# A change to a kernel

A Trainium2 kernel in raw Bass. Each change is traced through the code before it is run; then its result is given, and at the end why.

## The inputs

From the reference program:

~~~python
D_MODEL = 1024
BATCH = 1
SEQ = 256
DEPTH = 2
EPS = 1e-6
ROPE_THETA = 10000.0
NEG_INF = -1e30
D_FF = 2816
N_BRANCH = 3
MIX_WIDTH = 512
MLA_HEADS = 8
MLA_Q_RANK = 256
MLA_KV_RANK = 128
MLA_NOPE = 64
MLA_ROPE = 32
MLA_V = 64
MLA_QK = MLA_NOPE + MLA_ROPE
ATTN_BLOCK_Q = 128
GDN_HEADS = 4
GDN_DK = 128
GDN_DV = 128
GDN_CONV = 4
GDN_CHUNK = 64
MOBA_HEADS = 8
MOBA_DH = 64
MOBA_BLOCK = 256
MOBA_TOPK = 3
MOBA_QCHUNK = 64
IN_SPLITS = (
    MLA_Q_RANK,
    MLA_KV_RANK,
    MLA_ROPE,
    GDN_HEADS * GDN_DK,
    GDN_HEADS * GDN_DK,
    GDN_HEADS * GDN_DV,
    GDN_HEADS,
    GDN_HEADS,
    GDN_HEADS * GDN_DV,
    3 * MOBA_HEADS * MOBA_DH,
    N_BRANCH * D_MODEL,
)
D_IN = sum(IN_SPLITS)
SC_GROUPS = 8
SC_WIDTH = 512
SC_WIDTH_CONV = 3
CF_GROUPS = 8
CF_WIDTH = 512
CF_WIDTH_CONV = 31
EV_IN = 3 * SC_WIDTH + 2 * CF_WIDTH
EV_OUT_IN = SC_WIDTH + CF_WIDTH
LRU_HEADS = 8
LRU_WIDTH = 512
LRU_BLOCK = LRU_WIDTH // LRU_HEADS
LRU_CONV = 4
LRU_C = 8.0
def setup_inputs(seed=0):
    out = dict(first_inputs(seed))
    for name, value in second_inputs(seed + 1).items():
        if name != "x":
            out[name + "_2"] = value
    return out
def setup_inputs(seed=0):
    import zlib
    import numpy as np
    out = dict(_drawn_inputs(seed))
    spreads = {}
    factors = {'ffa_norm': 2.938,
     'mla_cq_norm': 8.0,
     'mla_ckv_norm': 8.0,
     'mla_q_norm': 8.0,
     'mla_k_norm': 8.0,
     'gdn_out_norm': 4.845,
     'moba_q_norm': 8.0,
     'moba_k_norm': 8.0,
     'ffb_norm': 3.761,
     'ev_cf_conv_b_2': 20.542,
     'ev_cf_ln_g_2': 21.388,
     'ev_cf_ln_b_2': 64.0,
     'od_lru_conv_b_2': 200.0,
     'od_lru_ba_2': 200.0,
     'od_lru_bx_2': 200.0,
     'od_q_norm_g_2': 143.672,
     'od_k_norm_g_2': 154.743,
     'ffn_conv_b_2': 64.0,
     'mix_norm_g_2': 2.86,
     'ffn_norm_g_2': 8.0,
     'od_lru_wa_2': 47.504,
     'od_lru_wx_2': 29.104,
     'od_lru_lam_2': 48.304,
     'od_lru_conv_w_2': 8.0}
    for name, (base, spread) in spreads.items():
        noise = np.random.default_rng([zlib.crc32(name.encode()), seed]).standard_normal(out[name].shape)
        drawn = base * np.exp(spread * noise) if base else spread * noise
        out[name] = jnp.asarray(drawn.astype(out[name].dtype))
    for name, factor in factors.items():
        out[name] = (out[name] * factor).astype(out[name].dtype)
    return out
~~~

## The kernel

This version passes the check below. Parts that the changes do not touch are left out, as marked.

~~~python
from contextlib import ExitStack
import numpy as np
import concourse.bass as bass
from concourse import mybir
F32 = mybir.dt.float32
F32R = mybir.dt.float32r
ACT = mybir.ActivationFunctionType
ALU = mybir.AluOpType
AX = mybir.AxisListType
PART = 128
TOK = 256
TT = TOK // PART
# ... lines 13 to 19 left out
UC = 1024
RAW = 3
SLOTS = 6
AHEAD = SLOTS - 1
# ... lines 24 to 28 left out
GH, GD, GK = 4, 128, 4
# ... lines 30 to 36 left out
DW = DG * DH * DD
# ... lines 38 to 40 left out
DIL_BANK = (6, 2, 0, 6, 6)
# ... lines 42 to 78 left out
def order():
# ... lines 80 to 83 left out
    def group(key, count, first=0):
        return [AT[key] + first + i for i in range(count)]
# ... lines 86 to 108 left out
    take("dil_in", [u for g in DIL_ORDER for u in group("dil_in", 4 if g < 4 else 2, 4 * g)])
# ... lines 110 to 113 left out
DIL_ORDER = (2, 1, 0, 3, 4)
# ... lines 115 to 122 left out
HALVED, N_HALVED = columns(
# ... lines 124 to 126 left out
WHOLE, N_WHOLE = columns(
# ... lines 128 to 135 left out
LATE, N_LATE = columns([("dneg", 9 * 128), ("wa", 512), ("wx", 512)])
# ... lines 137 to 176 left out
        self.sem, self.steps, self.done = sem, {s: n for n, s in enumerate(steps)}, 0
# ... lines 178 to 198 left out
def build(nc, stream, params, consts, late_in, x_in, out):
    with ExitStack() as ctx:
        def sb(name, shape, dt=F32):
            return ctx.enter_context(nc.sbuf_tensor(name, shape, dt))
        def sem(name):
            return ctx.enter_context(nc.semaphore(name))
        raw = sb("raw", [PART, RAW, UC])
        w_hi = sb("w_hi", [PART, SLOTS, UC], F32R)
        w_lo = sb("w_lo", [PART, SLOTS, UC], F32R)
# ... lines 208 to 210 left out
        a_hi, a_lo = a_both[:, :, 0, :], a_both[:, :, 1, :]
        par = sb("par", [PART, N_HALVED + N_WHOLE])
        con = sb("con", [PART, N_CONST])
        ones = sb("ones", [PART, PART])
        nhalf = sb("nhalf", [PART, 64])
        sc = sb("sc", [PART, 512])
# ... lines 217 to 219 left out
        ps = ctx.enter_context(nc.psum_tensor("ps", [PART, 8, 512], F32))
# ... lines 221 to 225 left out
        hi_ready, split_ready, unit_used = sem("hi_ready"), sem("split_ready"), sem("unit_used")
# ... lines 227 to 237 left out
        dve_chain, act_chain, pool_chain = sem("dve_chain"), sem("act_chain"), sem("pool_chain")
# ... lines 239 to 244 left out
        pe_ev = [Events(sem("pe_step"), PE_STEPS)]
        dve_ev = [Events(sem("dve_step"), DVE_STEPS)]
        act_ev = [Events(sem("act_step"), ACT_STEPS)]
        pool_ev = [Events(sem("pool_step"), POOL_STEPS)]
        PE, DV, AC, PO = pe_ev[0], dve_ev[0], act_ev[0], pool_ev[0]
        PE2, DV2 = Events(sem("pe_step2"), PE2_STEPS), Events(sem("dve_step2"), DVE2_STEPS)
        AC2, PO2 = Events(sem("act_step2"), ACT2_STEPS), Events(sem("pool_step2"), POOL2_STEPS)
        late_loaded, loop_chain2 = sem("late_loaded"), sem("loop_chain2")
        taps_loaded, taps_set = sem("taps_loaded"), sem("taps_set")
        u_stored, u_spread = [sem(f"u_stored{i}") for i in range(2)], [sem(f"u_spread{i}") for i in range(2)]
        ev_scaled = sem("ev_scaled")
        cf_th, sc_copy, pair_read, b_read = sem("cf_th"), sem("sc_copy"), sem("pair_read"), sem("b_read")
        part_read = sem("part_read")
        lru_copy, dil_copy = sem("lru_copy"), sem("dil_copy")
        d_scores, d_nmax, d_exp, d_p = sem("d_scores"), sem("d_nmax"), sem("d_exp"), sem("d_p")
        d_ptps, d_pt, d_o, d_hi, d_lo = sem("d_ptps"), sem("d_pt"), sem("d_o"), sem("d_hi"), sem("d_lo")
        def before(t):
            return t - sum(n < t for n in FFN_NORMS)
        def wide_tiles(F):
            return (FT - 3) * (F // FT) + F % FT - 1
        def gate_at(l, i):
            return POS["gates", l] + i if i < EARLY_GATES else POS["late_gates", l] + i - EARLY_GATES
        def fill_at(l, fill):
            kind, i = fill
            return gate_at(l, i) if kind == "g" else POS["branch_gdn", l] + i
        def pair_stats(p):
            return [sc[:, 448 + 16 * p + 4 * i:452 + 16 * p + 4 * i] for i in range(4)]
        def half(name, i=0, n=1):
            lo, _ = HALVED[name]
            return par[:, lo + i:lo + i + n]
        def whole(name, i=0, n=1):
            lo, _ = WHOLE[name]
# ... lines 277 to 281 left out
        def bank(b, lo=0, hi=512):
            return ps[:, b, lo:hi]
# ... lines 284 to 321 left out
        hrow = [slice(0, 64), slice(64, 128)]
# ... lines 323 to 373 left out
        qkv = reg(3088, TT, 3 * DW)
# ... lines 375 to 377 left out
        dil = {"k": qkv[:, :, DW:2 * DW], "q": qkv[:, :, 0:DW]}
# ... lines 379 to 387 left out
        def _(sp):
# ... lines 389 to 394 left out
            def load(u):
                sp.wait_ge(split_ready, u - RAW + 1)
# ... lines 397 to 403 left out
            def load_ffn(n0):
# ... lines 405 to 408 left out
                with sp.Fori(0, FT - 4) as r:
                    for i, shift in enumerate((1, 1, -2)):
                        u = n0 + 4 + i
                        sp.wait_ge(split_ready, 3 * r + u - RAW + 1)
# ... lines 413 to 437 left out
        def _(act):
# ... lines 439 to 443 left out
            def split(u, j=0):
                if u >= UNITS:
                    return
                act.wait_ge(raw_loaded[u % RAW], 16 * (u // RAW + 1 + 2 * j))
                if u >= SLOTS:
                    act.wait_ge(unit_used, u - SLOTS + 1 + 6 * j)
                nc.scalar.activation(w_hi[:, u % SLOTS, :], raw[:, u % RAW, :], ACT.Copy).then_inc(hi_ready, 1)
# ... lines 451 to 454 left out
            def mix_norm(l, t):
                for c in range(KC):
                    act.wait_ge(turned, 8 * (t - 1) + pair_of(c))
                    nc.scalar.activation(a_hi[:, 12 + c, :], turned_at(c, MIX_TURN), ACT.Copy, scale=whole(("mix", l), c)).then_inc(xg_hi, 1)
# ... lines 459 to 461 left out
                for c in range(KC):
                    act.wait_ge(xg_ready, 8 * l + pair_of(c))
                    nc.scalar.activation(tmp[:, c, :], turned_at(c, MIX_TURN), ACT.Copy, scale=whole(("mix", l), c)).then_inc(xg_copied, 1)
# ... lines 465 to 468 left out
            def ffn_norm(t, gain):
                if t == 0:
# ... lines 471 to 474 left out
                    nc.scalar.activation(sc[:, 0:1], ones[:, 0:1], ACT.Copy)
                    split(0)
                    act.wait_ge(gain_loaded, 16)
                    for c in range(KC):
                        act.wait_ge(x_loaded[c // 2], 16)
                        nc.scalar.activation(a_hi[:, c, :], x_feat[:, c, :], ACT.Copy, scale=whole(gain, c)).then_inc(h_hi_ready, 1)
# ... lines 481 to 487 left out
                for c in range(KC):
                    act.wait_ge(turned, 8 * (t - 1) + pair_of(c))
                    nc.scalar.activation(a_hi[:, c, :], turned_at(c, TURN), ACT.Copy, scale=whole(gain, c)).then_inc(h_hi_ready, 1)
# ... lines 491 to 497 left out
            def gating(F, p, j=0):
                act.wait_ge(gs_ready, F + 1 + 2 * j)
                nc.scalar.activation(th2[:, p, :], gus[:, p, 0:TOK], ACT.Tanh, scale=0.5).then_inc(gate_act, 1)
            def low_half(p, u_end, j=0):
                act.wait_ge(unit_used, u_end + 6 * j)
                nc.scalar.activation(glo, ps[:, 4 + 2 * p:6 + 2 * p, TOK:512], ACT.Copy).then_inc(lo_copied, 1)
            def gu_high(F, p, used, j=0):
                act.wait_ge(gu_ready, F + 1 + 2 * j)
                if used:
                    act.wait_ge(unit_used, used + 6 * j)
# ... lines 508 to 554 left out
            def gate_tile(l, i):
                act.wait_ge(unit_used, gate_at(l, i) + 1)
                nc.scalar.activation(gates[:, i, :], bank(6 + i % 2, 0, TOK), ACT.Tanh, scale=0.5).then_inc(gate_evac, 1)
            def exp_scores(g, scale, rs=None):
                p = g % 2
                by = (lambda e, tt: scale) if rs is None else (lambda e, tt: rs[:, 8 * tt + 2 * (g % 4) + e:8 * tt + 2 * (g % 4) + e + 1])
                neg, sums, _, _ = pair_stats(p)
                act.wait_ge(nmax_ready, g + 1)
                for e in range(2):
                    nc.scalar.activation(Pb[p][:, e, 0:128], bank(e, 0, 128), ACT.Exp, bias=neg[:, e:e + 1], scale=by(e, 0),
                                         accum_out=sums[:, e:e + 1])
                    i = nc.scalar.activation(Pb[p][:, e, 128:384], bank(e, 128, 384), ACT.Exp, bias=neg[:, 2 + e:3 + e],
                                             scale=by(e, 1), accum_out=sums[:, 2 + e:3 + e])
# ... lines 568 to 574 left out
            def attention(l, kind, chunk, scale, rs=None):
                n0 = 8 * l + 4 * kind
                for j in range(4):
# ... lines 578 to 586 left out
                    if j < 3:
                        exp_scores(n0 + j + 1, scale, rs)
# ... lines 589 to 595 left out
            def mixer(l):
# ... lines 597 to 599 left out
                act.wait_ge(unit_used, POS["small", l] + 4)
                act.wait_ge(rs_ready, 3 * l + 2)
                for j in range(TT):
                    i = nc.scalar.activation(small[:, j, :], bank(j, 0, SMALL), ACT.Copy, scale=sc[:, 4 + j:5 + j])
                i.then_inc(*AC.sig(l, "sm"))
                act.wait_ge(*AC.at(l, "sm"))
                nc.scalar.activation(sc[:, 40:48].rearrange("p (a b) -> p a b", b=4), small[:, :, 416:420], ACT.Tanh, scale=0.5)
# ... lines 607 to 609 left out
                nc.scalar.activation(sc[:, 64:72], sc[:, 48:56], ACT.Exp, scale=-1.0).then_inc(*AC.sig(l, "spe"))
# ... lines 611 to 613 left out
                act.wait_ge(unit_used, POS["moba_q", l] + 4)
                for j in range(TT):
                    i = nc.scalar.activation(mqkv[:, j, :], bank(4 + j), ACT.Copy, scale=sc[:, 4 + j:5 + j])
# ... lines 617 to 620 left out
                for p in range(6):
                    u = POS["gdn", l] + 2 * p
                    split(u + AHEAD); split(u + 1 + AHEAD)
                    act.wait_ge(unit_used, u + 2)
                    nc.scalar.activation(cb[:, 2 * p:2 * p + 2, 3:], bank((2 + p) % 6).rearrange("p (a b) -> p a b", b=TOK), ACT.Copy)
                    for q in range(2):
                        c = 2 * p + q
                        i = nc.scalar.activation(y[:, c, :], bank((2 + p) % 6, q * TOK, (q + 1) * TOK), ACT.Copy,
                                                 scale=half(("gconv", l), GK * c + GK - 1))
# ... lines 630 to 632 left out
                    if p == 1:
                        act.wait_ge(*PO.at(l, "crs"))
                        for j in range(TT):
                            nc.scalar.activation(cn[:, j, 0:QR], small[:, j, 0:QR], ACT.Copy, scale=sc[:, 228 + j:229 + j])
                            i = nc.scalar.activation(cn[:, j, QR:384], small[:, j, QR:384], ACT.Copy, scale=sc[:, 230 + j:231 + j])
# ... lines 638 to 643 left out
                def moba_copy(g):
                    act.wait_ge(unit_used, POS["moba", l] + 4 * g)
# ... lines 646 to 651 left out
                for f in range(3):
                    i = nc.scalar.activation(a_hi[:, 8 + f, :], bank(6 + f // 2, (f % 2) * TOK, (f % 2 + 1) * TOK), ACT.Copy,
                                             scale=whole(("cgain", l), f))
# ... lines 655 to 673 left out
                def z_tile(q):
                    act.wait_ge(unit_used, POS["z", l] + 2 * q + 2)
                    nc.scalar.activation(flat(zs[:, 2 * q:2 * q + 2, :]), bank(6 + q), ACT.Tanh, scale=0.5).then_inc(z_th, 1)
# ... lines 677 to 725 left out
                act.wait_ge(unit_used, u + 1)
                nc.scalar.activation(ksq, ps[:, 0:2, :], ACT.Square).then_inc(*AC.sig(l, "ksq"))
                split(u + 1 + AHEAD)
                act.wait_ge(unit_used, u + 2)
# ... lines 730 to 732 left out
                act.wait_ge(unit_used, u + 3)
# ... lines 734 to 743 left out
                for name, o, b, gain in turned:
# ... lines 745 to 755 left out
                    else:
                        nc.scalar.activation(o, v, ACT.Copy, scale=gain).then_inc(*AC.sig(l, name))
# ... lines 758 to 768 left out
            def current_tap(F, p, j=0):
# ... lines 770 to 773 left out
                nc.scalar.activation(gh2[:, p, :], gus[:, p, 0:TOK], ACT.Identity, scale=w, bias=b).then_inc(conv_in, 1)
            def even():
# ... lines 776 to 781 left out
                for i, units in enumerate(EV_SPLITS):
# ... lines 783 to 787 left out
                    nc.scalar.activation(lnth[:, i, :], ev_pair[i % 2][:, TOK:512], ACT.Tanh, scale=0.5).then_inc(cf_th, 1)
                store_u(1)
                def conv_out(p):
                    act.wait_ge(*PE2.at(0, f"cf{p}"))
                    for i in (2 * p, 2 * p + 1):
                        e = nc.scalar.activation(cf[:, i, :], bank(2 + p, (i % 2) * TOK, (i % 2 + 1) * TOK), ACT.Identity,
                                                 scale=0.5, bias=whole("cfbias", i))
# ... lines 795 to 828 left out
            def odd():
# ... lines 830 to 835 left out
                nc.scalar.activation(sc[:, 292:296], sc[:, 288:292], ACT.Exp, scale=-1.0).then_inc(*AC2.sig(0, "spe"))
                act.wait_ge(lru_copy, 4)
                nc.scalar.activation(gin, lg, ACT.Square).then_inc(*AC2.sig(0, "lgsq"))
                d0 = POS["dil_in"]
                def dil_split(*units):
                    for i in units:
                        split(d0 + i + AHEAD)
                act.wait_ge(rs_ready, NORMS - 1)
                def dil_evac(i):
                    g, n = DIL_ORDER[i], 4 if i < 4 else 2
                    act.wait_ge(unit_used, d0 + 4 * i + n)
                    b, w = DIL_BANK[i], 128 * n
                    for j in range(TT):
                        e = nc.scalar.activation(qkv[:, j, 512 * g:512 * g + w], bank(b + j, 0, w), ACT.Copy, scale=sc[:, 4 + j:5 + j])
                    e.then_inc(dil_copy, 1)
                def squares(i, copied):
                    act.wait_ge(dil_copy, copied)
                    nc.scalar.activation(dsq[i], dil[i], ACT.Square).then_inc(*AC2.sig(0, i + "sq"))
                for o, b, bias, step in ((thr, 2, "lru_ba", "r"), (thi, 4, "lru_bx", "i")):
                    act.wait_ge(*PE2.at(0, step))
                    for i in range(4):
                        q = nc.scalar.activation(o[:, i, :], bank(b + i // 2, (i % 2) * TOK, (i % 2 + 1) * TOK), ACT.Tanh,
                                                 scale=0.5, bias=half(bias, i))
                    q.then_inc(*AC2.sig(0, step + "th"))
                dil_split(0)
                act.wait_ge(*DV2.at(0, "sp4"))
                act.wait_ge(*AC2.at(0, "rth"))
                for i in range(4):
                    k = sc[:, 296 + i:297 + i]
                    q = nc.scalar.activation(aa[:, i, :], thr[:, i, :], ACT.Exp, scale=k, bias=k)
                q.then_inc(*AC2.sig(0, "a"))
                dil_split(1)
                for i in range(4):
                    k = sc[:, 296 + i:297 + i]
                    q = nc.scalar.activation(tqb[:, i, :], thr[:, i, :], ACT.Tanh, scale=k, bias=k)
                q.then_inc(*AC2.sig(0, "tq"))
                dil_split(2)
                act.wait_ge(*DV2.at(0, "gin"))
                nc.scalar.activation(gin, gin, ACT.Tanh, scale=0.7978845608028654).then_inc(*AC2.sig(0, "gth"))
                dil_split(3)
                dil_evac(0)
                act.wait_ge(*DV2.at(0, "m2"))
                nc.scalar.activation(thr, thr, ACT.Sqrt).then_inc(*AC2.sig(0, "mult"))
                dil_split(4, 5, 6, 7)
                dil_evac(1)
                squares("k", 2)
                dil_split(8, 9, 10, 11)
                dil_evac(2)
                squares("q", 3)
                act.wait_ge(*PE2.at(0, "kT"))
                nc.scalar.activation(flat(kTd), ps[:, 3:6, :], ACT.Copy, scale=dgain).then_inc(*AC2.sig(0, "kT"))
                act.wait_ge(*PE2.at(0, "qT"))
                nc.scalar.activation(flat(qTd), ps[:, 0:3, :], ACT.Copy).then_inc(*AC2.sig(0, "qT"))
                dil_split(12)
                def d_exps(h):
                    p = h % 2
                    act.wait_ge(d_nmax, h + 1)
                    s = sc[:, 304 + 16 * p:320 + 16 * p]
                    for g in range(DG):
                        rs = [drs["q"][:, 12 * j + DH * g + h:12 * j + DH * g + h + 1] for j in range(TT)]
                        nc.scalar.activation(Pd[p][:, g, 0:128], bank(3 * p + g, 0, 128), ACT.Exp, bias=s[:, 0:1],
                                             scale=rs[0], accum_out=s[:, 2 + g:3 + g])
                        q = nc.scalar.activation(Pd[p][:, g, 128:384], bank(3 * p + g, 128, 384), ACT.Exp, bias=s[:, 1:2],
                                                 scale=rs[1], accum_out=s[:, 5 + g:6 + g])
                    q.then_inc(d_exp, 1)
                def od_split(k):
                    split(POS["od_out"] + k + AHEAD)
                dil_split(13)
                d_exps(0)
                dil_evac(3)
                d_exps(1)
                dil_split(14)
                d_turned(0)
                act.wait_ge(*DV2.at(0, "ylru"))
                nc.scalar.activation(a_hi[:, 8:12, :], thi, ACT.Copy).then_inc(*AC2.sig(0, "ylru_hi"))
                d_turned(1)
                dil_split(15)
                dil_evac(4)
                dil_split(16)
                d_exps(2)
                d_high(0)
                d_exps(3)
                d_turned(2)
                dil_split(17)
                od_split(0)
                d_turned(3)
                od_split(1)
# ... lines 923 to 955 left out
        def _(pool):
# ... lines 957 to 996 left out
            for j in range(TAP_STEP):
                r, m = slice(TAP_ROWS * j, TAP_ROWS * (j + 1)), len(range(j, CFK, TAP_STEP))
# ... lines 999 to 1002 left out
            for c in range(4):
                part = slice(n_taps // 4 * c, n_taps // 4 * (c + 1))
# ... lines 1005 to 1016 left out
        def _(dve):
# ... lines 1018 to 1027 left out
            V.memset(ones[:], 1.0).then_inc(consts_set, 1)
            def split(u, j=0):
                if u >= UNITS:
                    return
                dve.wait_ge(hi_ready, u + 1 + 6 * j)
                V.tensor_tensor(w_lo[:, u % SLOTS, :], raw[:, u % RAW, :], w_hi[:, u % SLOTS, :], ALU.subtract
                                ).then_inc(split_ready, 1)
            def update(t, units, factor, gain=None):
                for i in range(4):
                    if i < 3:
                        dve.wait_ge(bank_done, 3 * (t - 1) + i + 1)
                    else:
                        dve.wait_ge(unit_used, units)
# ... lines 1041 to 1044 left out
            def store(t, units):
                for c in range(KC):
                    if c < KC - 2:
                        dve.wait_ge(bank_done, 3 * (t - 1) + c // 2 + 1)
                    else:
                        dve.wait_ge(unit_used, units)
# ... lines 1051 to 1071 left out
            def gained_low(t, c, gain):
# ... lines 1073 to 1076 left out
                V.scalar_tensor_tensor(a_lo[:, c, :], turned_at(c, TURN) if t else x_feat[:, c, :], whole(gain, c), a_hi[:, c, :],
                                       ALU.mult, ALU.subtract).then_inc(h_ready, 1)
            def scaled_narrow(p, u_end):
                dve.wait_ge(unit_used, u_end)
# ... lines 1081 to 1086 left out
            def mixer_low(l, t, c):
                dve.wait_ge(xg_hi, 8 * l + pair_of(c))
                V.scalar_tensor_tensor(a_lo[:, 12 + c, :], turned_at(c, MIX_TURN), whole(("mix", l), c), a_hi[:, 12 + c, :], ALU.mult, ALU.subtract
                                       ).then_inc(xg_ready, 1)
            def mix_norm(l, t):
# ... lines 1092 to 1097 left out
                def low(c):
                    dve.wait_ge(h_hi_ready, 8 * t + c + 4)
                    V.tensor_tensor(a_lo[:, c:c + 4, :], tmp[:, c:c + 4, :], a_hi[:, c:c + 4, :], ALU.subtract).then_inc(h_ready, 4)
# ... lines 1101 to 1120 left out
            def gu_low(F, p, j=0):
                dve.wait_ge(gu_hi_ready, F + 1 + 2 * j)
                V.tensor_tensor(a_lo[:, 8 + p, :], gu2[:, p, :], a_hi[:, 8 + p, :], ALU.subtract).then_inc(gu_split, 1)
# ... lines 1124 to 1199 left out
            def score_max(g, scale, rs=None):
                neg, _, mx, _ = pair_stats(g % 2)
# ... lines 1202 to 1206 left out
                if rs is None:
                    V.tensor_scalar(neg, mx, -scale, None, ALU.mult).then_inc(nmax_ready, 1)
# ... lines 1209 to 1213 left out
            def normalise(g):
                p = g % 2
                _, sums, _, rec = pair_stats(p)
# ... lines 1217 to 1220 left out
            def o_low(g, chunk):
                dve.wait_ge(o_hi, g + 1)
                V.tensor_tensor(a_lo[:, chunk, :], bank(4 + g % 2, 0, TOK), a_hi[:, chunk, :], ALU.subtract
                                ).then_inc(o_split, 1)
            def merge(l, i):
                n, dp = (1, 2, 0)[i // 4], i % 4
                dve.wait_ge(unit_used, POS["branch_gdn", l] + i + 1)
# ... lines 1228 to 1238 left out
            def attention(l, kind, chunk, scale, rs=None):
                n0 = 8 * l + 4 * kind
                if kind:
                    score_max(n0, scale, rs)
                for j in range(4):
                    first, (second,) = FILLS[kind][j]
                    if j < 3:
                        normalise(n0 + j)
                    if j or kind:
                        for f in first:
# ... lines 1249 to 1251 left out
                    if j < 3:
                        score_max(n0 + j + 1, scale, rs)
                    if kind == 0 and j == 0:
                        dve.wait_ge(*AC.at(l, "oz_hi"))
                        V.tensor_tensor(a_lo[:, 12:16, :], reg(8192, 4, TOK), a_hi[:, 12:16, :], ALU.subtract
# ... lines 1257 to 1302 left out
            def mixer(l):
# ... lines 1304 to 1320 left out
                def latents(p):
                    if p < 0:
                        V.tensor_copy(diag[:, LN:LD], ones[:, 0:LR])
# ... lines 1324 to 1379 left out
                for f in range(3):
                    i = V.scalar_tensor_tensor(a_lo[:, 8 + f, :], bank(6 + f // 2, (f % 2) * TOK, (f % 2 + 1) * TOK),
# ... lines 1382 to 1537 left out
                halves = lambda v: v.rearrange("p (t n) -> p t n", t=TT)
                dve.wait_ge(*AC.at(l, "ksq"))
                link(V.tensor_reduce(ssk, flat(ksq).rearrange("p (a b) -> p a b", b=LN), AX.X, ALU.add))
                link(V.tensor_tensor(halves(ssk), halves(ssk), over(ssr, LH), ALU.add))
# ... lines 1542 to 1554 left out
                V.tensor_tensor(kl[:, :, LN:LD].rearrange("p (t h) d -> p t h d", t=TT), kr.unsqueeze(2).broadcast_to([PART, TT, LH, LR]),
                                halves(rk).unsqueeze(3).broadcast_to([PART, TT, LH, LR]), ALU.mult).then_inc(*DV.sig(l, "mlak"))
# ... lines 1557 to 1564 left out
                for dp in range(4):
# ... lines 1566 to 1568 left out
                    V.tensor_tensor(a_lo[:, 2 * dp:2 * dp + 2, :], msum[:, dp, :].rearrange("p (a b) -> p a b", b=TOK), a_hi[:, 2 * dp:2 * dp + 2, :],
# ... lines 1570 to 1598 left out
            def even(t):
# ... lines 1600 to 1605 left out
                for i in range(4):
                    dve.wait_ge(unit_used, n0 + 2 * i + 2)
# ... lines 1608 to 1615 left out
                def short_in(i):
                    dve.wait_ge(unit_used, n0 + 10 + 2 * i)
# ... lines 1618 to 1637 left out
                def short_out(q):
                    dve.wait_ge(unit_used, b0 + 2 + 2 * q)
# ... lines 1640 to 1642 left out
                def short_low(q):
                    dve.wait_ge(*AC2.at(0, f"ysc_hi{q}"))
                    V.tensor_tensor(a_lo[:, 8 + 2 * q:10 + 2 * q, :], o2[:, 2 * q:2 * q + 2, :], a_hi[:, 8 + 2 * q:10 + 2 * q, :],
# ... lines 1646 to 1694 left out
                for p in range(2):
                    dve.wait_ge(*AC2.at(0, f"o2_hi{p}"))
                    V.tensor_tensor(a_lo[:, 12 + 2 * p:14 + 2 * p, :], o2[:, 4 + 2 * p:6 + 2 * p, :], a_hi[:, 12 + 2 * p:14 + 2 * p, :],
# ... lines 1698 to 1700 left out
            def odd(t):
# ... lines 1702 to 1708 left out
                for q in range(4):
                    dve.wait_ge(unit_used, n0 + 2 * q + 2)
# ... lines 1711 to 1728 left out
                d0 = POS["dil_in"]
# ... lines 1730 to 1734 left out
                split(d0 + AHEAD)
# ... lines 1736 to 1740 left out
                split(d0 + 1 + AHEAD)
                dve.wait_ge(*PE2.at(0, "dgT"))
                V.tensor_copy(dgain, bank(1, 0, 1)).then_inc(*DV2.sig(0, "dgcol"))
                split(d0 + 2 + AHEAD)
# ... lines 1745 to 1748 left out
                split(d0 + 3 + AHEAD)
                dve.wait_ge(*AC2.at(0, "gth"))
                tick(V.scalar_tensor_tensor(flat(gin), flat(gin), 1.0, flat(lg), ALU.add, ALU.mult))
                for i in range(4, 8):
                    split(d0 + i + AHEAD)
# ... lines 1754 to 1758 left out
                split(d0 + 8 + AHEAD)
# ... lines 1760 to 1770 left out
                split(d0 + 9 + AHEAD)
                variances("q")
                for i in range(10, 13):
                    split(d0 + i + AHEAD)
# ... lines 1775 to 1797 left out
                    V.tensor_scalar(Pd[p][:, :, 128:384], Pd[p][:, :, 128:384], rec[:, 3:4], None, ALU.mult).then_inc(d_p, 1)
                def part(j):
                    dve.wait_ge(unit_used, POS["od_out"] + j + 1)
                    for q in range(TT):
                        v = x[:, q, TOK * j:TOK * (j + 1)]
                        e = V.tensor_tensor(v, bank(7, q * TOK, (q + 1) * TOK), v, ALU.add)
                        if q:
                            e.then_inc(part_read, 1)
                        else:
                            tick(e)
                def od_split(k):
                    split(POS["od_out"] + k + AHEAD)
                dve.wait_ge(late_loaded, 16)
                dmax(0)
                dmax(1)
                dnorm(0)
                split(d0 + 13 + AHEAD)
                need(scan)
                V.scalar_tensor_tensor(flat(thi), flat(gin), 0.5, flat(tqb), ALU.mult, ALU.mult).then_inc(*DV2.sig(0, "ylru"))
                dnorm(1)
                split(d0 + 14 + AHEAD)
                dve.wait_ge(*AC2.at(0, "ylru_hi"))
                V.tensor_tensor(a_lo[:, 8:12, :], thi, a_hi[:, 8:12, :], ALU.subtract).then_inc(*DV2.sig(0, "ylru_lo"))
                split(d0 + 15 + AHEAD)
                dmax(2)
                part(0)
                dmax(3)
                d_low(0)
                dnorm(2)
                split(d0 + 16 + AHEAD)
                part(1)
                dnorm(3)
                split(d0 + 17 + AHEAD)
# ... lines 1831 to 1839 left out
            def d_low(pair):
                dve.wait_ge(d_hi, pair + 1)
                V.tensor_tensor(a_lo[:, 12 + pair, :], bank(6, TOK * pair, TOK * (pair + 1)), a_hi[:, 12 + pair, :], ALU.subtract).then_inc(d_lo, 1)
# ... lines 1843 to 1876 left out
        def _(pe):
            def mm(o, a, b, start=True, stop=True, **k):
                return nc.tensor.matmul(o, a, b, start=start, stop=stop, **k)
            def first_stat():
# ... lines 1881 to 1883 left out
                for q in range(2):
                    for j in range(TT):
                        i = mm(bank(5, j, j + 1), ssum[:, q, 128 * j:128 * j + 128], ones[:, 0:1], start=(q == 0 and j == 0),
# ... lines 1887 to 1903 left out
            def ffn_spread(t):
                pe.wait_ge(diag_ready, t + 1)
                mm(bank(5, 0, TOK), ones[:], diag[:]).then_inc(bc_ready, 1)
            def mix_spread(l, t):
                pe.wait_ge(xg_copied, 8 * l + 8)
                pe.wait_ge(diag_ready, t + 1)
                mm(bank(7, 0, TOK), ones[:], diag[:]).then_inc(bc_ready, 1)
            def fm(u, o, j=0, t=None, middle=None, ks=range(KC)):
                s = u % SLOTS
                pe.wait_ge(split_ready, u + 1 + 6 * j)
                for k in ks:
# ... lines 1915 to 1918 left out
                    w = slice(k * 128, (k + 1) * 128)
                    mm(o, w_hi[:, s, w], a_hi[:, k, :], start=(k == 0), stop=False)
                    mm(o, w_hi[:, s, w], a_lo[:, k, :], start=False, stop=False)
                    i = mm(o, w_lo[:, s, w], a_hi[:, k, :], start=False, stop=(k == KC - 1))
                if KC - 1 in ks:
                    i.then_inc(unit_used, 1)
            def fm_wide(u, b, j=0):
                for q in range(2):
                    s = (u + q) % SLOTS
                    pe.wait_ge(split_ready, u + q + 1 + 6 * j)
                    for k in range(KC):
                        w = slice(k * 128, (k + 1) * 128)
                        mm(bank(b + q), w_hi[:, s, w], flat(a_both[:, k, :, :]), start=(k == 0), stop=False)
                for q in range(2):
                    s = (u + q) % SLOTS
                    for k in range(KC):
                        w = slice(k * 128, (k + 1) * 128)
                        i = mm(bank(b + q, 0, TOK), w_lo[:, s, w], a_hi[:, k, :], start=False, stop=(k == KC - 1))
                    i.then_inc(unit_used, 1)
            def fm_pair(u, b, t):
                s = [(u + q) % SLOTS for q in range(2)]
                o = [bank(b, q * TOK, (q + 1) * TOK) for q in range(2)]
                for k in range(KC):
                    w = slice(k * 128, (k + 1) * 128)
                    pe.wait_ge(h_hi_ready, 8 * t + k + 1)
                    for q in range(2):
                        if k == 0:
                            pe.wait_ge(split_ready, u + q + 1)
                        mm(o[q], w_hi[:, s[q], w], a_hi[:, k, :], start=(k == 0 and q == 0), stop=False, skip_group_check=True)
                        mm(o[q], w_lo[:, s[q], w], a_hi[:, k, :], start=False, stop=False, skip_group_check=True)
                for k in range(KC):
                    w = slice(k * 128, (k + 1) * 128)
                    pe.wait_ge(h_ready, 8 * t + k + 1)
                    for q in range(2):
                        i = mm(o[q], w_hi[:, s[q], w], a_lo[:, k, :], start=False, stop=(k == KC - 1), skip_group_check=True)
                        if k == KC - 1:
                            i.then_inc(unit_used, 1)
            def km(u, chunk, first, last, j=0):
                s = u % SLOTS
                pe.wait_ge(split_ready, u + 1 + 6 * j)
                for n in range(KC):
                    o = bank(n // 2, (n % 2) * TOK, (n % 2 + 1) * TOK)
                    w = slice(n * 128, (n + 1) * 128)
                    mm(o, w_hi[:, s, w], a_hi[:, chunk, :], start=(first and n % 2 == 0), stop=False, skip_group_check=True)
                    mm(o, w_hi[:, s, w], a_lo[:, chunk, :], start=False, stop=False, skip_group_check=True)
                    i = mm(o, w_lo[:, s, w], a_hi[:, chunk, :], start=False, stop=last, skip_group_check=True)
                    if last and n % 2 and n < KC - 1:
                        i.then_inc(bank_done, 1)
                i.then_inc(unit_used, 1)
            def km_tokens(u, chunk, first, last, j=0):
                s = u % SLOTS
                pe.wait_ge(split_ready, u + 1 + 6 * j)
                for n in range(2):
                    w = slice(512 * n, 512 * n + 512)
                    for tt in range(TT):
                        o, tk = bank(TT * n + tt), slice(128 * tt, 128 * tt + 128)
                        mm(o, a_hi[:, chunk, tk], w_hi[:, s, w], start=first, stop=False)
                        mm(o, a_hi[:, chunk, tk], w_lo[:, s, w], start=False, stop=False)
                        i = mm(o, a_lo[:, chunk, tk], w_hi[:, s, w], start=False, stop=last)
                        if last and (n, tt) != (1, TT - 1):
                            i.then_inc(bank_done, 1)
                i.then_inc(unit_used, 1)
            def tm(u, b, cols, kts, k0, first, last, t=None, c0=0, raw_of=None, middle=None):
                s = u % SLOTS
                pe.wait_ge(split_ready, u + 1)
                step = UC // kts
                for i in range(kts):
                    k = k0 + i
# ... lines 1987 to 1992 left out
                    w = slice(i * step, i * step + cols)
                    for j in range(TT):
                        o = bank(b + j, 0, cols)
                        tk = slice(128 * j, 128 * j + 128)
                        st, sp_ = first and i == 0, last and i == kts - 1
                        mm(o, a_hi[:, c0 + k, tk], w_hi[:, s, w], start=st, stop=False)
                        mm(o, a_hi[:, c0 + k, tk], w_lo[:, s, w], start=False, stop=False)
                        q = mm(o, a_lo[:, c0 + k, tk], w_hi[:, s, w], start=False, stop=sp_)
                q.then_inc(unit_used, 1)
            def ffn(n0, F0, t):
# ... lines 2003 to 2010 left out
                def down(f, u, first, last, j=0):
                    pe.wait_ge(gu_split, F0 + f + 1 + 2 * j)
                    (km if t == NORMS - 1 else km_tokens)(u, 8 + f % 2, first, last, j)
# ... lines 2014 to 2016 left out
                else:
                    pe.wait_ge(consts_set, 1)
                    for _ in range(WARM):
                        mm(bank(7, 0, 128), ones[:], ones[:])
# ... lines 2021 to 2050 left out
            def branch_unit(l, i):
# ... lines 2052 to 2056 left out
                s = u % SLOTS
                pe.wait_ge(split_ready, u + 1)
                for d in range(2):
                    o = bank(6 + i % 2, d * TOK, (d + 1) * TOK)
                    for k in range(4):
                        w, c = slice(k * 256 + d * 128, k * 256 + d * 128 + 128), 8 + 4 * n + k
                        mm(o, w_hi[:, s, w], a_hi[:, c, :], start=(k == 0), stop=False)
                        mm(o, w_hi[:, s, w], a_lo[:, c, :], start=False, stop=False)
                        q = mm(o, w_lo[:, s, w], a_hi[:, c, :], start=False, stop=(k == 3))
                q.then_inc(unit_used, 1)
# ... lines 2067 to 2117 left out
            def mixer(l, t):
# ... lines 2119 to 2124 left out
                for i in range(12):
                    if i == 4:
                        ev(DV, "g")
                        mm(bank(6, 0, 8), const("tri"), sc[:, 240:248])
                        mm(bank(6, 8, 12), ones[:], sc[:, 240:244])
# ... lines 2130 to 2156 left out
                for qk in range(2):
                    for tt in range(2):
                        for h in range(4):
                            c = qk * 8 + tt * 4 + h
                            i = mm(bank(0, c, c + 1), tmp[:, qk * 4 + h, 128 * tt:128 * tt + 128], ones[:, 0:1])
# ... lines 2162 to 2194 left out
                halves = [(b, e) for b in range(8) for e in range(2)]
                def small(bk, f, step, blocks=halves):
# ... lines 2197 to 2199 left out
                for m in range(1, LEVELS - 1):
# ... lines 2201 to 2208 left out
                    small(2, lambda o, r, b: mm(o, XTh[r, b, :], U[r, b, :]), ("X", m),
                          halves if m < LEVELS - 2 else halves[0::2])
# ... lines 2211 to 2263 left out
                hp = lambda n: slice(64 * (n % 2), 64 * (n % 2) + 64)
# ... lines 2265 to 2271 left out
                s = u % SLOTS
                pe.wait_ge(split_ready, u + 1)
                for n in range(2):
                    for j in range(TT):
                        tk = slice(128 * j, 128 * j + 128)
                        o, w = bank(2 * n + j), slice(512 * n, 512 * n + 512)
                        mm(o, a_hi[:, 10, tk], w_hi[:, s, w], start=True, stop=False)
                        mm(o, a_hi[:, 10, tk], w_lo[:, s, w], start=False, stop=False)
                        i = mm(o, a_lo[:, 10, tk], w_hi[:, s, w], start=False, stop=True)
                i.then_inc(unit_used, 1)
# ... lines 2282 to 2284 left out
                s = (u + 2) % SLOTS
                pe.wait_ge(split_ready, u + 3)
                for j in range(TT):
                    tk = slice(128 * j, 128 * j + 128)
                    for k in range(2):
                        o, w = bank(7, TOK * j, TOK * j + TOK), slice(512 * k, 512 * k + 256)
                        mm(o, a_hi[:, 8 + k, tk], w_hi[:, s, w], start=(k == 0), stop=False)
                        mm(o, a_hi[:, 8 + k, tk], w_lo[:, s, w], start=False, stop=False)
                        i = mm(o, a_lo[:, 8 + k, tk], w_hi[:, s, w], start=False, stop=(k == 1))
                i.then_inc(unit_used, 1)
# ... lines 2295 to 2319 left out
            def even(t):
# ... lines 2321 to 2331 left out
                def conv(p):
                    pe.wait_ge(u_spread[p], 16 * TAP_STEP)
                    pe.wait_ge(pair_read, 4)
                    for i in (2 * p, 2 * p + 1):
                        for g in range(TAP_GROUPS):
                            for q in range(TAP_STEP):
                                b, r = TAP_STEP * i + q, slice(TAP_ROWS * q, TAP_ROWS * (q + 1))
# ... lines 2339 to 2352 left out
                for i in range(4):
                    pe.wait_ge(*AC2.at(0, f"cf{i // 2}"))
                    e = mm(bank(4, 0, TOK), ones[:], cf[:, i, :], start=(i == 0), stop=(i == 3))
# ... lines 2356 to 2358 left out
                for c in range(4):
                    pe.wait_ge(*AC2.at(0, f"lnsq{c // 2}"))
                    for j in range(TT):
                        e = mm(bank(5, j, j + 1), tmp[:, c, 128 * j:128 * j + 128], ones[:, 0:1], start=(c == 0 and j == 0),
# ... lines 2363 to 2367 left out
                mm(bank(4, 0, TOK), ones[:], diag[:]).then_inc(*PE2.sig(0, "lnbc"))
# ... lines 2369 to 2378 left out
            def odd(t):
                n0 = POS["lru_in"]
                turn_x(t, TURN)
                fm_pair(n0, OD_BANK[0], t)
                for i in range(2, 8):
                    fm(n0 + i, bank(OD_BANK[i // 2], (i % 2) * TOK, (i % 2 + 1) * TOK),
                       middle=(lambda: ffn_spread(t)) if i == 3 else None)
                d0 = POS["dil_in"]
                def dil_units(i, first=0, count=4):
                    b = DIL_BANK[i]
                    for n in range(first, first + count):
                        if i < 4:
                            tm(d0 + 4 * i + n, b, 512, 2, 2 * n, n == 0, n == 3)
                        else:
                            tm(d0 + 16 + n, b, 256, 4, 4 * n, n == 0, n == 1)
                pe.wait_ge(*DV2.at(0, "xc"))
                pe.wait_ge(late_loaded, 16)
                for name, b, step in (("wa", 2, "r"), ("wx", 4, "i")):
                    lo = LATE[name][0]
                    for i in range(4):
                        e = mm(bank(b + i // 2, (i % 2) * TOK, (i % 2 + 1) * TOK), late[:, lo + 128 * i:lo + 128 * i + 128], xc[:, i, :])
                    e.then_inc(*PE2.sig(0, step))
                pe.wait_ge(*DV2.at(0, "dg"))
                nc.tensor.transpose(bank(1, 0, 128), diag[:, 0:128], ident).then_inc(*PE2.sig(0, "dgT"))
                pe.wait_ge(lru_copy, 3)
                dil_units(0)
                pe.wait_ge(lru_copy, 4)
                pe.wait_ge(*AC2.at(0, "rth"))
                dil_units(1)
                pe.wait_ge(*DV2.at(0, "dgcol"))
                dil_units(2)
                pe.wait_ge(dil_copy, 1)
                dil_units(3, 0, 1)
                def turned(qk, step):
                    for c in range(6):
                        for tt in range(2):
                            o = (c % 2) * TOK + 128 * tt
                            e = nc.tensor.transpose(bank(3 * qk + c // 2, o, o + 128),
                                                    qkv[:, tt, DW * qk + 128 * c:DW * qk + 128 * c + 128], ident)
# ... lines 2418 to 2420 left out
                pe.wait_ge(dil_copy, 2)
                turned(1, "kT")
                pe.wait_ge(dil_copy, 3)
                turned(0, "qT")
                dil_units(3, 1, 1)
# ... lines 2426 to 2443 left out
                def pv(pair):
                    pe.wait_ge(d_pt, 2 * pair + 2)
                    o = [ps[r, 6, TOK * pair:TOK * (pair + 1)] for r in hrow]
                    def vd(tt, g, n):
                        lo = 2 * DW + 64 * (4 * g + 2 * pair + n)
                        return qkv[:, tt, lo:lo + 64]
# ... lines 2450 to 2456 left out
                def part(j):
                    u = POS["od_out"] + j
                    if j:
                        pe.wait_ge(part_read, j)
                    s = u % SLOTS
                    pe.wait_ge(split_ready, u + 1)
                    for tt in range(TT):
                        o, tk = bank(7, tt * TOK, (tt + 1) * TOK), slice(128 * tt, 128 * tt + 128)
                        for k in range(4):
                            w = slice(k * 256, k * 256 + 256)
                            mm(o, a_hi[:, 8 + k, tk], w_hi[:, s, w], start=(k == 0), stop=False)
                            mm(o, a_hi[:, 8 + k, tk], w_lo[:, s, w], start=False, stop=False)
                            e = mm(o, a_lo[:, 8 + k, tk], w_hi[:, s, w], start=False, stop=(k == 3))
# ... lines 2470 to 2475 stand in the diff
                turn(1)
                dil_units(4, 1, 1)
                scores(1)
                pe.wait_ge(*DV2.at(0, "ylru_lo"))
                pe.wait_ge(dil_copy, 5)
                part(0)
                pv(0)
                part(1)
                turn(2)
                part(2)
                turn(3)
                pe.wait_ge(d_lo, 1)
                part(3)
                pv(1)
                km_tokens(POS["od_out"] + 4, 12, True, False)
                pe.wait_ge(d_lo, 2)
                km_tokens(POS["od_out"] + 5, 13, False, True)
# ... lines 2493 to 2500 left out
def kernel(**inputs):
# ... lines 2502 to 2504 left out
    stream = np.zeros((UNITS, PART, UC), np.float32)
    def fm(u, w):
        n = w.shape[1] // 128
        stream[u:u + n] = w.reshape(8, 128, n, 128).transpose(2, 1, 0, 3).reshape(n, 128, UC)
    def tm(u, w, kts=2):
        n, c = w.shape[0] // (128 * kts), w.shape[1]
        stream[u:u + n].reshape(n, 128, kts, UC // kts)[:, :, :, :c] = w.reshape(n, kts, 128, c).transpose(0, 2, 1, 3)
    def km(u, w):
        stream[u:u + w.shape[0] // 128] = w.reshape(-1, 128, DM)
    def ffn(u, gate, up, down):
        g = np.empty((3 * FT, 128, UC), np.float32)
        gt, ut = (w.reshape(8, 128, FT, 128).transpose(2, 1, 0, 3).reshape(FT, 128, UC) for w in (gate, up))
# ... lines 2517 to 2520 left out
    for l in range(DEPTH):
# ... lines 2522 to 2536 left out
        stream[AT["up", l] + 2] = ukv.reshape(128, LH, 2, 64).transpose(0, 2, 1, 3).reshape(128, UC)
        b = a["w_branch"][l].reshape(3, 4, 128, 4, 256).transpose(3, 0, 2, 1, 4).reshape(12, 128, UC)
# ... lines 2539 to 2584 left out
    for name, k in (("wa", "od_lru_wa_2"), ("wx", "od_lru_wx_2")):
        lo, _ = LATE[name]
# ... lines 2587 to 2597 left out
~~~

## The check

Each version is built for the chip and then run in the instruction-level simulator with its race detector on. The run must end, and the outputs must be finite and agree with the reference within bounds. A version can fail by a data race, a semaphore race, a deadlock, NaN or inf, wrong values, a read of memory that it has not written, or a refusal by the build. The simulator fills memory that was never written with NaN and refuses most reads of bytes that still belong to an earlier tile.

## Change 1, to the kernel above

~~~diff
--- before.py
+++ after.py
@@ -2470,6 +2470,8 @@
                     e.then_inc(unit_used, 1)
                 scores(0)
                 dil_units(3, 2, 2)
+                for _ in range(20):
+                    mm(bank(0, 384, 512), ones[:], ones[:])
                 pe.wait_ge(dil_copy, 4)
                 dil_units(4, 0, 1)
                 turn(0)
~~~

### Trace

1. The diff has one hunk, in the PE program inside `odd`. Between `dil_units(3, 2, 2)` and `pe.wait_ge(dil_copy, 4)` it adds 20 trips of `mm(bank(0, 384, 512), ones[:], ones[:])`. It touches PSUM bank 0, columns 384 to 511, all 128 partitions, and reads `ones`. It adds no wait, increment, allocation or shape.

2. Are the operands legal and written? `ones` is `[PART, PART]` F32, filled by `V.memset(ones[:], 1.0).then_inc(consts_set, 1)`. PE waits `consts_set` before the `WARM` matmuls, which use the same pair of operands. The output is 128 fp32 columns inside one bank. Each trip has default `start=True, stop=True`, so each is a closed group that overwrites. This closes: no build refusal and no unwritten read is visible.

3. What holds bank 0 at that point? Two lines above the addition is `scores(0)`, whose body is not printed. Its consumer is printed: `d_exps(h)` has `p = h % 2` and reads `bank(3 * p + g, 0, 128)` and `bank(3 * p + g, 128, 384)`. For h=0, g=0 that is bank 0, columns 0 to 383. The next groups read banks 1 and 2; h=1 reads banks 3 to 5. Thus the score tile of head 0 lives in bank 0 and is read by ScalarE after PE issues `scores(0)`. DVE's `dmax(0)`, whose body is left out, leads to `d_nmax`, on which ScalarE waits.

4. Do the bytes overlap? The new writes cover 384 to 511; the printed reads end at 383. No score value is replaced. `start=True` clears the written-bits of the whole bank over the quadrants that the output touches, here all four, but leaves data alone. The scores are not being accumulated after `scores(0)`, so values probably survive. Byte disjointness does not settle safety: the Trainium skill's PSUM page states that a TensorE write and a ScalarE or VectorE read in one bank and quadrant collide even at disjoint columns, with wrong read data and an error. Here all four quadrants are written.

5. Does any wait put the reads before the writes? The PE sequence is `scores(0)`, `dil_units(3, 2, 2)`, 20 fillers, then `pe.wait_ge(dil_copy, 4)`. `dil_units(3, 2, 2)` runs n=2 and n=3: `tm(d0 + 14, 6, ...)` and `tm(d0 + 15, 6, ...)`, on banks 6 and 7. The printed wait in each is `split_ready, u + 1`; the larger target is d0+16. Lines inside `tm` are partly omitted, but these calls leave `t` and `middle` at None.

6. Can `split_ready` at d0+16 imply that the reads ended? With AHEAD = 5, unit d0+15 is split by `split(d0 + 10 + AHEAD)`, the first trip of `for i in range(10, 13)` on DVE. The last trip splits d0+17. All of this stands before `dmax(0)` on DVE. So PE can pass both waits before DVE starts on the maximum, and before ScalarE starts `d_exps(0)`.

7. Does the following wait help? `pe.wait_ge(dil_copy, 4)` is met by `dil_evac(3)`, which ScalarE issues after `d_exps(0)`. That is the first printed wait after `scores(0)` that could show these exponentials were passed, and it comes after the fillers. A wait behind an instruction does not hold that instruction back.

8. Trip by trip: trip 0, trip 10 and trip 19 all write the same 128 columns of bank 0 with nothing between them. PE order covers the fillers among themselves and against `scores(0)`. On the other side, `act.wait_ge(d_nmax, 1)` orders ScalarE after the maximum only, and no increment is attached to a filler. The exponentials of bank 0 are therefore unordered with all 20 writes in either direction.

9. Could later users suffer? `turn(0)` is partly unprinted, and its destination is not settled here. Fillers and `turn(0)` share the PE queue, and matmuls complete in program order. No semaphore count changes, so no new deadlock or semaphore race appears. Nearby code also guards by bank: `pv(1)` writes bank 6 at columns 256 to 511, and `pe.wait_ge(d_lo, 1)` stands before it although `d_low(0)` reads columns 0 to 255.

10. Weighing: operands, counts and finite values hold. The fault is 20 PE writes into bank 0 with no order against ScalarE's reads of the head-0 scores. The forecast is a reported PSUM bank conflict between PE and a score reader. The remaining doubt is whether the detector counts disjoint columns when timing keeps the accesses apart.

Verdict before the run: it fails with a data race (chance of passing: 10 in 100).

### Result

The version failed with a data race.

~~~text
PsumBankConflict: PSUM bank conflict (core 0): PE WRITE(ps) and the earlier DVE WRITE(ps) both use PSUM bank 0, partitions 0-31, and nothing orders them: the earlier instruction is DVE instruction #1953 and engine PE is only synchronized with DVE instructions through #1950.
Prior Instruction I-6044 : DVE TensorTensor wait:S[d_scores]>=1 out=[dt.float32@ps_set:[[4096, 128], [512, 3], [1, 384]]] in=[dt.float32@ps_set:[[4096, 128], [512, 3], [1, 384]], dt.float32@gates_set:[[6144, 128], [1, 1152]]] op=AluOpType.add  update:S[dve_chain]++1
Current Instruction I-14952 :  PE Matmult out=[dt.float32@ps_set+384:[[4096, 128], [1, 128]]] in=[dt.float32@ones_set:[[128, 128], [1, 128]], dt.float32@ones_set:[[128, 128], [1, 128]]] start_tensor_calc=True stop_tensor_calc=True tile_size=(128, 128) tile_position=(0, 0) 
~~~

## Trying a fix

Steps 4 to 6 found it: the filler, I-14952 on PE, shares bank 0 with head 0's scores. The prior party is DVE's in-place add I-6044, DVE instruction #1953; PE is synchronized through #1950. The fillers need a bank whose readers `scores(0)` already awaited: bank 5.

~~~diff
--- before.py
+++ after.py
@@ -2472,5 +2472,5 @@
                 dil_units(3, 2, 2)
                 for _ in range(20):
-                    mm(bank(0, 384, 512), ones[:], ones[:])
+                    mm(bank(5, 384, 512), ones[:], ones[:])
                 pe.wait_ge(dil_copy, 4)
                 dil_units(4, 0, 1)
~~~

`turned(1, "kT")` last used bank 5, and ScalarE's copies into `kTd` and `qTd` precede `scores(0)`, which likely waits for both. Head 1's scores enter banks 3 to 5 only with the later `scores(1)`, in PE order. No count changes. The remaining risk is an unprinted reader of bank 5, or a wait in `scores(0)` that does not cover `kT`; both look unlikely. Chance of passing: 91 in 100.

The patched version failed with a data race.

~~~text
PsumBankConflict: PSUM bank conflict (core 0): DVE READ(ps) and the earlier PE WRITE(ps) both use PSUM bank 5, partitions 0-31, and nothing orders them: the earlier instruction is PE instruction #10607 and engine DVE is only synchronized with PE instructions through #10577. Two engines may not access one 2048-byte PSUM bank within the same 32-partition quadrant at the same time, reads included and whether or not their bytes overlap (here partitions 0-127 on PE and 0-127 on DVE): the bank is one single-ported RAM per partition and the hardware does not arbitrate. On trn2 the NEFF runs to completion and NRT reports TRAINIUM_NC_ERROR_TYPE_PSUM_COLLISION (NRT_EXEC_COMPLETED_WITH_ERR, code 1004), a colliding read can return corrupted data and a colliding Activation or DVE write is mostly dropped; measured for every pairing of a PE write, an Activation read or write and a DVE read or write in one block, clean across quadrants and across banks. Order the two with a semaphore wait, or put them on different banks. (neuron-cc's scheduler fences such pairs, in a pass concourse does not run; Til
~~~

### A second try, on top of the first

The first patch fell short: bank 5 was held too. The message names a DVE read of bank 5, the filler as likely PE #10607, and DVE synchronized with PE through #10577, likely within `scores(0)`; its end is cut. DVE runs `dmax(0)`, `dmax(1)`, `dnorm(0)`, while PE runs `turn(0)` and `turn(1)` before `scores(1)`. So `scores(0)` likely writes heads 0 and 1, banks 0 to 5, and `dmax(1)` reads bank 5. `dil_units(3, 2, 2)` holds banks 6 and 7 until `dil_evac(3)`, so no bank is free. A wait is needed. `d_exps(0)` raises `d_exp` after its last read of banks 0 to 2, having waited for `d_nmax`. Waiting for `d_exp` at 1 frees bank 0 and leaves the fillers before the `dil_copy` wait.

~~~diff
--- before.py
+++ after.py
@@ -2471,6 +2471,7 @@
                 scores(0)
                 dil_units(3, 2, 2)
+                pe.wait_ge(d_exp, 1)
                 for _ in range(20):
-                    mm(bank(5, 384, 512), ones[:], ones[:])
+                    mm(bank(0, 384, 512), ones[:], ones[:])
                 pe.wait_ge(dil_copy, 4)
                 dil_units(4, 0, 1)
~~~

The wait orders ScalarE's reads of bank 0 before the fillers, and through `d_nmax` the DVE add and maximum. `d_exps(0)` needs no PE work behind the new wait, so no deadlock is visible. The increment of `d_exps(1)` follows the counted one on ScalarE, so an uncounted increment is safe. The remaining risk is an unprinted later reader of bank 0. Chance of passing: 92 in 100.

The patched version passed the check.

The pass confirms that a wait on `d_exp` before the fillers cures the fault; the patched version was not run on a chip. What `scores(0)` writes, its waits, and the order of the in-place add before the rise of `d_nmax` are inferred, since those lines are left out. The first forecast's "only with the later `scores(1)`" is false: bank 5 had a reader that needed no later PE work. The patch gives up the fillers' overlap with head 0's maximum and exponentials.

## Why change 1 failed

PSUM is guarded by bank and quadrant, not by byte: disjoint columns of one bank still need an order between two engines. The rule comes from the message and from the Trainium skill's PSUM page. Before the change, PE work between `scores(0)` and `pe.wait_ge(dil_copy, 4)` stayed in banks 6 and 7, away from the scores.

A run on a chip could end with an error and wrong data if the two accesses coincide (not run): the page reports a collision error and mostly dropped VectorE writes, with TensorE against a VectorE write at disjoint columns seen on one host only.

The trace in hindsight. Steps 4 to 6 decided it and hold: the bank rule despite disjoint columns, then `split_ready` at d0+16 met before `dmax(0)`.

Step 10 is incomplete: it puts the fault "against ScalarE's reads of the head-0 scores", which are unordered too, while the pair reported is PE against the earlier DVE in-place add. Step 3 could not see that write: it likely stands in `dmax`, whose body is left out.

The results settle the doubt in step 10: disjoint columns are flagged where no synchronization orders the two engines. The destination of `turn(0)`, left open in step 9, is still not settled.

To carry over. When matmuls are added as filler, check for every other engine that reads or writes that PSUM bank in the same quadrants, even in other columns, and find the wait that puts each such access before the first added matmul or after the last. Before moving filler to another bank, make the same check there.
